# A change to a kernel

A Trainium2 kernel in Tile for eight cores. Each change is traced through the code before it is run; then its result is given, and at the end why.

## The inputs

From the reference program:

~~~python
D_MODEL = 1024
BATCH = 1
SEQ = 1024
DEPTH = 2
CHUNK = 64
N_META = 16
N_MIXERS = 2
EPS = 1e-6
GLA_HEADS = 4
GLA_KEY = D_MODEL // 2
GLA_DK = GLA_KEY // GLA_HEADS
GLA_DV = D_MODEL // GLA_HEADS
GLA_GATE_RANK = 16
GLA_TAU = 16.0
GLA_IN = 2 * GLA_KEY + 2 * D_MODEL
ATT_HEADS = 8
ATT_HEAD_DIM = D_MODEL // ATT_HEADS
KV_LATENT = 256
IDX_HEADS = 8
IDX_DIM = 64
TOPK_MAX = 256
Q_BLOCK = 128
DSA_IN = ATT_HEADS * ATT_HEAD_DIM + KV_LATENT + IDX_HEADS * IDX_DIM + IDX_DIM + IDX_HEADS
REL_BUCKETS = 32
REL_MAX_DIST = 128
D_FF = -(-(8 * D_MODEL) // (3 * 256)) * 256
N_GLA = (DEPTH + 1) // 2
N_DSA = DEPTH // 2
kernel_name = "hybrid_gla_dsa_streaming_trunk"
_drawn_inputs = setup_float32
def setup_float32(seed: int = 0) -> dict:
    key = jax.random.key(0)
    ks = jax.random.split(key, 20)
    nrm = lambda k, shape, fan_in: jax.random.normal(k, shape, jnp.float32) * fan_in ** -0.5
    gain = lambda k, shape: 1.0 + 0.05 * jax.random.normal(k, shape, jnp.float32)
    return {
        "x": jax.random.normal(ks[0], (BATCH, SEQ, D_MODEL), jnp.float32),
        "meta": jax.random.normal(ks[1], (N_META, D_MODEL), jnp.float32),
        "norm_mix": gain(ks[2], (DEPTH, D_MODEL)),
        "norm_ffn": gain(ks[3], (DEPTH, D_MODEL)),
        "norm_final": gain(ks[4], (D_MODEL,)),
        "gla_w_in": nrm(ks[5], (N_GLA, D_MODEL, GLA_IN), D_MODEL),
        "gla_w_a1": nrm(ks[6], (N_GLA, D_MODEL, GLA_GATE_RANK), D_MODEL),
        "gla_w_a2": nrm(ks[7], (N_GLA, GLA_GATE_RANK, GLA_KEY), GLA_GATE_RANK),
        "gla_b_a": 0.1 * jax.random.normal(ks[8], (N_GLA, GLA_KEY), jnp.float32),
        "gla_g_out": gain(ks[9], (N_GLA, D_MODEL)),
        "gla_w_out": nrm(ks[10], (N_GLA, D_MODEL, D_MODEL), D_MODEL),
        "dsa_w_in": nrm(ks[11], (N_DSA, D_MODEL, DSA_IN), D_MODEL),
        "dsa_g_kv": gain(ks[12], (N_DSA, KV_LATENT)),
        "dsa_w_uk": nrm(ks[13], (N_DSA, ATT_HEADS, KV_LATENT, ATT_HEAD_DIM), KV_LATENT),
        "dsa_w_uv": nrm(ks[14], (N_DSA, ATT_HEADS, KV_LATENT, ATT_HEAD_DIM), KV_LATENT),
        "dsa_w_out": nrm(ks[15], (N_DSA, ATT_HEADS * ATT_HEAD_DIM, D_MODEL), ATT_HEADS * ATT_HEAD_DIM),
        "rel_bias": 0.5 * jax.random.normal(ks[16], (REL_BUCKETS, ATT_HEADS), jnp.float32),
        "ffn_w_in": nrm(ks[17], (DEPTH, D_MODEL, 2 * D_FF), D_MODEL),
        "ffn_w_out": nrm(ks[18], (DEPTH, D_FF, D_MODEL), D_FF),
    }
def setup_float32(seed=0):
    import zlib
    import numpy as np
    out = dict(_drawn_inputs(seed))
    spreads = {}
    factors = {'dsa_g_kv': 6.639}
    for name, (base, spread) in spreads.items():
        noise = np.random.default_rng([zlib.crc32(name.encode()), seed]).standard_normal(out[name].shape)
        drawn = base * np.exp(spread * noise) if base else spread * noise
        out[name] = __import__('jax').numpy.asarray(drawn.astype(out[name].dtype))
    for name, factor in factors.items():
        out[name] = (out[name] * factor).astype(out[name].dtype)
    return out
def setup_inputs():
    return {k: jnp.asarray(v).astype(jnp.bfloat16) for k, v in setup_float32(0).items()}
~~~

## The kernel

This version passes the check below. Parts that the changes do not touch are left out, as marked.

~~~python
import ml_dtypes
import numpy as np
import concourse.bass as bass
import concourse.tile as tile
from concourse import mybir
from concourse.replica_groups import get_cc_xor_peer_info
F32 = mybir.dt.float32
F32R = mybir.dt.float32r
BF = mybir.dt.bfloat16
F16 = mybir.dt.float16
AF = mybir.ActivationFunctionType
ALU = mybir.AluOpType
AX = mybir.AxisListType
D = 1024
# ... lines 15 to 17 left out
BIG = 1.0e18
# ... lines 19 to 55 left out
def kernel(tc, ins, outs):
    nc = tc.nc
    V, S, G, T, Y = nc.vector, nc.scalar, nc.gpsimd, nc.tensor, nc.sync
# ... lines 59 to 66 left out
    vhd = V.partition_id() // 2
    gpid = G.partition_id()
# ... lines 69 to 71 left out
    with contextlib.ExitStack() as top:
# ... lines 73 to 75 left out
        dram = top.enter_context(tc.tile_pool(name="dram", bufs=1, space=bass.MemoryType.DRAM))
# ... lines 77 to 81 left out
        def refine(pool, y, m, shape, tg):
            t = pool.tile(shape, F32, name="nt" + tg)
            V.tensor_tensor(t[:], y, y, ALU.mult)
            V.scalar_tensor_tensor(t[:], t[:], -0.5, m, ALU.mult, ALU.mult)
            V.scalar_tensor_tensor(y, t[:], 1.5, y, ALU.add, ALU.mult)
# ... lines 87 to 89 left out
        qch, is_a, is_b = percore[:, 0:1], percore[:, 1:2], percore[:, 2:3]
        identb = ctile([128, 128], BF, "identb")
        identh = ctile([128, 128], F16, "identh")
# ... lines 93 to 101 left out
        for i in range(8):
            G.memset(io8[:, i : i + 1], 255.0 - i)
        hT = wk.tile([128, 8, 2, 66], F32, name="hT")
        with contextlib.ExitStack() as st:
# ... lines 106 to 110 left out
            for t in range(4):
                Y.dma_start(out=xr[:, t, :], in_=x[0, bass.ds(half * 512 + t * 128, 128), :])
# ... lines 113 to 118 left out
            G.dma_start(out=gv2[0:16, :], in_=ins["norm_ffn"].rearrange("a (k p) -> (a k) p", p=128))
            G.dma_start(out=gv2[16:18, :], in_=ins["dsa_g_kv"].rearrange("a (k p) -> (a k) p", p=128))
            G.dma_start(out=gv2[18:20, :], in_=ins["gla_g_out"].rearrange("a (k p) -> (a k) p", p=128))
            w3 = ins["gla_w_in"][0].rearrange("(k p) c -> p k c", p=128)
            wkv = pa.tile([128, 8, 400], BF, name="wkv")
            for b in range(2):
                sl = slice(4 * b, 4 * b + 4)
                Y.dma_start(out=wkv[:, sl, 0:128], in_=w3[:, sl, bass.ds(hd * 128 + 512, 128)])
                Y.dma_start(out=wkv[:, sl, 128:384], in_=w3[:, sl, bass.ds(hd * 256 + 1024, 256)])
# ... lines 128 to 132 left out
            G.dma_start(out=wa2[0:16, :], in_=ins["gla_w_a2"][0])
            G.dma_start(out=wa2[16:17, :], in_=ins["gla_b_a"][:, :])
# ... lines 135 to 138 left out
            G.dma_start(out=rb[:], in_=ins["rel_bias"][:, :])
            G.dma_start(out=ohs[:], in_=oh_d[:, :])
            wq = pa.tile([128, 8, 128], BF, name="wq")
            wr = pa.tile([128, 8, 256], BF, name="wr")
            Y.dma_start(out=wq[:], in_=w3[:, :, bass.ds(hd * 128, 128)])
            Y.dma_start(out=percore[:], in_=per_d[bass.ds(pid, 1), :, :].rearrange("a p c -> (a p) c"))
            Y.dma_start(out=wr[:], in_=w3[:, :, bass.ds(hd * 256 + 2048, 256)])
            xo = pa.tile([128, D], BF, name="xo")
            mo = pa.tile([2, D], BF, name="mo")
            Y.dma_start(out=xo[0:64, :], in_=x[0, bass.ds(pid * 64, 64), :])
            Y.dma_start(out=xo[64:128, :], in_=x[0, bass.ds(pid * 64 + 512, 64), :])
            Y.dma_start(out=mo[:], in_=meta[bass.ds(pid * 2, 2), :])
# ... lines 151 to 153 left out
            V.tensor_copy(identh[:], ident)
# ... lines 155 to 164 left out
            V.tensor_copy(pick[:, 0:1], pick[:, bass.ds(vhd * 2, 1)])
# ... lines 166 to 202 left out
            def square(t):
                n, src = (128, xr[:, t, :]) if t < 4 else (16, mr[:])
                junk = pa2.tile([128, D], F32, name="junk", tag="junk")
                S.activation(junk[0:n, :], src, AF.Square, accum_out=ss[0:n, t : t + 1])
            for ko in range(8):
                tp = ps.tile([128, 528], BF, name="tp", **(dict(tag=f"kv{ko % 4}") if ko % 4 > 1 else dict(tag="a", bufs=2)))
# ... lines 209 to 213 left out
                S.activation(hh[:, ko, :], tp[:], AF.Copy, scale=gT[:, ko : ko + 1])
                V.scalar_tensor_tensor(hl[:, ko, :], tp[:], gT[:, ko : ko + 1], hh[:, ko, :], ALU.mult, ALU.subtract)
# ... lines 216 to 229 left out
            V.tensor_scalar(ms[:], ss[:], 1.0 / D, EPS, ALU.mult, ALU.add)
            S.activation(rs[:], ms[:], AF.Ln)
            S.activation(rs[:], rs[:], AF.Exp, scale=-0.5)
# ... lines 233 to 254 left out
            def v_rows(t):
                S.activation(vsb[:, t, :], kvp[t][:, 128:384], AF.Copy, scale=rs2[:, t : t + 1])
# ... lines 257 to 273 left out
            V.tensor_reduce(msum[0:16, 0, :], mmp[0:16, 0].rearrange("p a w -> p w a"), AX.X, ALU.add)
# ... lines 275 to 280 left out
            for b in range(2):
                V.tensor_scalar(na[:, H[b]], zp[:, H[b]], 0.0, None, ALU.max)
                V.scalar_tensor_tensor(na[:, H[b]], zp[:, H[b]], 0.0, na[:, H[b]], ALU.min, ALU.subtract)
                S.activation(na[:, H[b]], na[:, H[b]], AF.Exp)
# ... lines 285 to 291 left out
            for b in range(2):
                S.activation(na[:, H[b]], na[:, H[b]], AF.Ln, bias=1.0)
            V.tensor_scalar(nm[:], zm[:], 0.0, None, ALU.max)
            V.scalar_tensor_tensor(nm[:], zm[:], 0.0, nm[:], ALU.min, ALU.subtract)
            for b in range(2):
                V.scalar_tensor_tensor(gsb[:, H[b]], zp[:, H[b]], 0.0, na[:, H[b]], ALU.min, ALU.subtract)
            S.activation(nm[:], nm[:], AF.Exp)
            S.activation(nm[:], nm[:], AF.Ln, bias=1.0)
            V.scalar_tensor_tensor(gm[:], zm[:], 0.0, nm[:], ALU.min, ALU.subtract)
# ... lines 301 to 307 left out
            for b in range(2):
                q_mm(b)
                T.matmul(rcp[:, H[b]], umat, gsb[:, H[b]], start=True, stop=True)
                S.activation(
                    ee[:, 2 * b : 2 * b + 2, :].rearrange("p a b -> p (a b)"), rcp[:, H[b]], AF.Exp, scale=1.0 / 16.0
# ... lines 313 to 327 left out
            V.tensor_reduce(msum[:, 1:7, :], mmp[:, 1:7].rearrange("p s a w -> p s w a"), AX.X, ALU.add)
# ... lines 329 to 333 left out
            S.activation(dec[:], totp[:], AF.Exp, scale=1.0 / 16.0)
# ... lines 335 to 338 left out
            smeta = pa.tile([128, 256], F32, name="smeta")
# ... lines 340 to 342 left out
            for c in range(8):
# ... lines 344 to 346 left out
                if c == 0:
                    V.tensor_copy(loc[:, 0, :], kvo)
                    G.tensor_copy(cum[:, 0:1], dec[:, 0:1])
                else:
                    V.scalar_tensor_tensor(state[c], state[c - 1], dec[:, c : c + 1], kvo, ALU.mult, ALU.add)
                    G.tensor_tensor(cum[:, c : c + 1], cum[:, c - 1 : c], dec[:, c : c + 1], ALU.mult)
                if c in (1, 3, 5):
                    q_mm(3 + c // 2)
                if c == 1:
                    rcm = ps.tile([128, 16], F32, name="rcm", tag="a", bufs=2)
                    T.matmul(rcm[:], gm[:], umat[0:16, 0:16], start=True, stop=True)
                    S.activation(kdm[:], rcm[:], AF.Exp, scale=1.0 / 16.0)
# ... lines 359 to 364 left out
                if c == 5:
                    smp = ps.tile([128, 256], F32, name="smp", tag="a", bufs=2)
                    T.matmul(smp[:], mrow[:, 0:128], mrow[:, 128:384], start=True, stop=True)
                    S.copy(smeta[:], smp[:])
            for ko in (6, 7):
                q_mm(ko)
            G.tensor_copy(sfin[:, 256:257], cum[:, 7:8])
            sall = pa.tile([128, 8, 257], F32, name="sall")
            with tc.collective(replica_groups=GROUPS, shared_outs=[sall[:]], sems=1) as cc:
                inc = cc.remote_dma_broadcast_einops(sall[:], sfin[:], remote_sem=cc.sems[0], repeat="R p f -> S p R f")
                cc.wait_inc(cc.sems[0], inc, acquire=[sall[:]])
# ... lines 376 to 384 left out
                o = ps.tile([128, 256], F32, name="rp", tag="m", bufs=2)
                for ko in range(8):
                    for src in (hh, hl):
                        T.matmul(
                            o[:],
                            src[:, ko, t * 128 : (t + 1) * 128],
                            wr[:, ko, :],
                            start=ko == 0 and src is hh,
                            stop=ko == 7 and src is hl,
                        )
                return o
            def r_gate(t, o):
                S.activation(srg[:, t, :], o[:], AF.Silu, scale=rs[:, t : t + 1])
            def residual(k2):
                tp = ps.tile([128, 2, 132], BF, name="tpo", tag="a", bufs=2)
                for k in range(2):
                    ko = 2 * k2 + k
                    T.transpose(tp[:, k, 0:128], xo[:, ko * 128 : (ko + 1) * 128], identb[:])
                    T.transpose(tp[:, k, 128:130], mo[:, ko * 128 : (ko + 1) * 128], identb[0:2, 0:2])
                S.copy(hT[:, 2 * k2 : 2 * k2 + 2, :, 0:64], tp[:, :, 0:128].rearrange("p k (a b) -> p k a b", a=2))
                for a in range(2):
                    V.tensor_copy(hT[:, 2 * k2 : 2 * k2 + 2, a, 64:66], tp[:, :, 128:130])
            rp0 = r_mm(0)
            comb = pa.tile([128, 8, 2, 2, 66], F16, name="comb")
            omp = ps.tile([128, 2, 16], F32, name="omp", tag="a", bufs=2)
            for e in range(2):
                T.matmul(omp[:, e, :], smeta[:, e * 128 : (e + 1) * 128], qm[:], start=True, stop=True)
            omr = pa.tile([128, 2, 16], F32, name="omr")
            omq = pa.tile([128, 2, 16], F32, name="omq")
# ... lines 414 to 419 stand in the diff
                T.matmul(
                    op[c // 2][p0 : p0 + 64, :],
                    qT[:, c * 64 : (c + 1) * 64],
                    state[c],
                    start=True,
                    stop=False,
                    skip_group_check=True,
                )
                if c == 3:
                    osp = ps.tile([128, 16], F32, name="osp", tag="a", bufs=2)
                    for e in range(2):
                        T.matmul(osp[:], onesf[:], omq[:, e, :], start=e == 0, stop=e == 1)
                    mm = pa.tile([128, 16], F32, name="mm")
                    my = pa.tile([128, 1, 16], F32, name="my")
                    V.tensor_scalar(mm[:], osp[:], 1.0 / 256.0, EPS, ALU.mult, ALU.add)
                    S.activation(my[:, 0, :], mm[:], AF.Ln)
# ... lines 436 to 447 stand in the diff
            oy = pa.tile([128, 4], F32, name="oy")
            ot = pa.tile([128, 4], F32, name="ot")
            ojk = pa.tile([128, 256], F32, name="ojk")
            for t in range(4):
                T.matmul(
                    op[t][:], qc[:, t * 128 : (t + 1) * 128], sin[:], start=False, stop=True, skip_group_check=True
                )
                S.activation(ojk[:], op[t][:], AF.Square, accum_out=oss[:, t : t + 1])
            gps2 = ps.tile([128, 20], BF, name="gps2", tag="a", bufs=2)
            T.transpose(gps2[:], gv2[:], identb[0:20, 0:20])
            V.tensor_copy(gT[:, 16:36], gps2[:])
            V.tensor_tensor(om[:], oss[:], rs2n[:, 0:4], ALU.mult)
            S.activation(oy[:], om[:], AF.Ln, bias=epsc[:, 0:1])
            S.activation(oy[:], oy[:], AF.Exp, scale=-0.5)
            act_set("silu_and_others")
            V.tensor_scalar(om[:], om[:], EPS, None, ALU.add)
            V.tensor_tensor(ot[:], oy[:], oy[:], ALU.mult)
            V.tensor_tensor(oy[:], oy[:], rs[:, 0:4], ALU.mult)
            V.scalar_tensor_tensor(ot[:], ot[:], -0.5, om[:], ALU.mult, ALU.mult)
            V.scalar_tensor_tensor(oy[:], ot[:], 1.5, oy[:], ALU.add, ALU.mult)
            def head_gate(t):
                f = pa2.tile([128, 256], F32, name="ogf", tag="ogf", bufs=4)
                V.scalar_tensor_tensor(f[:], op[t][:], oy[:, t : t + 1], srg[:, t, :], ALU.mult, ALU.mult)
                return f
            def flip(t, f):
                tpc = []
                for e in range(2):
                    o = ps.tile([128, 128], F32, name="tpc", **(dict(tag="a", bufs=2) if e else dict(tag=f"kv{t}")))
                    T.transpose(o[:], f[:, e * 128 : (e + 1) * 128], ident)
                    tpc.append(o[:].rearrange("p (s w) -> p s w", w=64))
                for e in range(2):
                    S.activation(comb[:, 2 * t : 2 * t + 2, 0, e, 0:64], tpc[e], AF.Copy, scale=gT[:, 34 + e : 35 + e])
                for e in range(2):
                    hi, lo = [comb[:, 2 * t : 2 * t + 2, a, e, 0:64] for a in range(2)]
                    V.scalar_tensor_tensor(lo, tpc[e], gT[:, 34 + e : 35 + e], hi, ALU.mult, ALU.subtract)
# ... lines 483 to 496 left out
            for e in range(2):
# ... lines 498 to 501 left out
                V.scalar_tensor_tensor(lo, src, g, hi, ALU.mult, ALU.subtract)
# ... lines 503 to 508 left out
            for c in range(5):
                tb = ps.tile([8, 416], F32, name="tb", **(dict(tag="m", bufs=2) if c < 2 else dict(tag=f"kv{c - 2}")))
# ... lines 511 to 515 left out
            G.dma_start(out=tabd[:], in_=tabs[:])
            ogr = wk.tile([128, 8, 264], F16, name="ogr", tag="oh")
# ... lines 518 to 533 left out
        kc = pw2.tile([128, 1040], F32, name="kc")
        bias = pw1.tile([128, 8, 1040], BF, name="bias")
        ukT = pw1.tile([128, 8, 2, 128], BF, name="ukT")
        def load_dsa():
            for r in range(2):
                Y.dma_start(out=wkd[:, :, r * 64 : r * 64 + 64], in_=src[:, :, 1792:1856])
            Y.dma_start(out=wd[:, :, 1280:1864], in_=src[:, :, 1280:1864])
            Y.dma_start(out=wd[:, :, 0:1280], in_=src[:, :, 0:1280])
            Y.dma_start(out=uk[:], in_=ins["dsa_w_uk"][0].rearrange("h (e p) d -> p h e d", p=128))
            Y.dma_start(out=uv[:], in_=ins["dsa_w_uv"][0].rearrange("h (e p) d -> p h e d", p=128))
            Y.dma_start(out=kc[:], in_=kc_d[0:1, :].to_broadcast([128, 1040]))
        def acc_banks(ps, nm):
            t = [ps.tile([128, 512], F32, name=f"{nm}{b}", tag=f"acc{b}") for b in range(3)]
            return t, [
                t[b][:, 0 : n * 132].rearrange("p (a w) -> p a w", a=n) for b, n in enumerate((3, 3, 2))
            ]
        pbc = contextlib.ExitStack()
        psbc = pbc.enter_context(tc.psum_pool(name="psBC", bufs=1))
        accBt, accB = acc_banks(psbc, "accB")
        rv = ogr[:].rearrange("p r (a e w) -> p r a e w", a=2, e=2)
        for m in range(8):
            o = accBt[m // 3][:, (m % 3) * 132 : (m % 3) * 132 + 132]
            for kk in range(8):
                for a in range(2):
                    T.matmul(
                        o,
                        wgo[:, kk, m * 128 : (m + 1) * 128],
                        rv[:, 2 * (kk // 2) : 2 * (kk // 2) + 2, a, kk % 2, :],
                        start=kk == 0 and a == 0,
# ... lines 563 to 569 stand in the diff
            for b, (k0, k1) in enumerate(((0, 3), (3, 6), (6, 8))):
                n = k1 - k0
                if add is not None:
                    V.tensor_tensor(src[:, k0:k1, :], src[:, k0:k1, :], add[b], ALU.add)
                S.activation(sq[:, k0:k1, :], src[:, k0:k1, :], AF.Square)
                G.tensor_tensor(
                    hg[:, k0:k1, :],
                    src[:, k0:k1, :],
                    gT[:, gcol + k0 : gcol + k1].unsqueeze(2).to_broadcast([128, n, ntok]),
                    ALU.mult,
                )
                for k in range(k0, k1):
                    T.matmul(sp[:], onesr[:], sq[:, k, :], start=k == 0, stop=k == 7)
            y = pool.tile([128, ntok], F32, name="y" + tg)
            m = pool.tile([128, ntok], F32, name="m" + tg)
            S.activation(y[:], sp[:], AF.Ln, bias=epsc[:, 0:1], scale=1.0 / D)
            S.activation(y[:], y[:], AF.Exp, scale=-0.5)
            if precise:
                V.tensor_scalar(m[:], sp[:], 1.0 / D, EPS, ALU.mult, ALU.add)
                refine(pool, y[:], m[:], [128, ntok], tg)
            yb = y[:].unsqueeze(1).to_broadcast([128, 2, ntok])
            for k2 in range(4):
                sl = slice(2 * k2, 2 * k2 + 2)
                if precise:
                    V.tensor_tensor(hg[:, sl, :], hg[:, sl, :], yb, ALU.mult)
                    S.copy(hi_out[:, sl, :], hg[:, sl, :])
                    G.tensor_tensor(lo_out[:, sl, :], hg[:, sl, :], hi_out[:, sl, :], ALU.subtract)
# ... lines 597 to 603 stand in the diff
            for b, (k0, k1) in enumerate(((0, 3), (3, 6), (6, 8))):
                n = k1 - k0
                V.tensor_tensor(src[:, k0:k1, :], src[:, k0:k1, :], add[b], ALU.add)
                V.tensor_tensor(
                    hg[:, k0:k1, :],
                    src[:, k0:k1, :],
                    gT[:, gcol + k0 : gcol + k1].unsqueeze(2).to_broadcast([128, n, 132]),
                    ALU.mult,
                )
                S.copy(hi[:, k0:k1, :], hg[:, k0:k1, :])
                S.activation(sq[:, k0:k1, :], src[:, k0:k1, :], AF.Square)
                (G if b < 2 else V).tensor_tensor(lo[:, k0:k1, :], hg[:, k0:k1, :], hi[:, k0:k1, :], ALU.subtract)
            for k in range(8):
                T.matmul(sp[:], onesr[:], sq[:, k, :], start=k == 0, stop=k == 7)
            y = pool.tile([128, 132], F32, name="y" + tg)
            m = pool.tile([128, 132], F32, name="m" + tg)
            S.activation(y[:], sp[:], AF.Ln, bias=epsc[:, 0:1], scale=1.0 / D)
            S.activation(y[:], y[:], AF.Exp, scale=-0.5)
            V.tensor_scalar(m[:], sp[:], 1.0 / D, EPS, ALU.mult, ALU.add)
            refine(pool, y[:], m[:], [128, 132], tg)
            return y, hg
        def ffn_load(i, j, pool=ffp):
            w = pool.tile([128, 8, 2, 256], BF, name="fw", tag="fw")
            src = ins["ffn_w_in"][i].rearrange("(k p) c -> p k c", p=128)
            Y.dma_start(out=w[:, :, 0, :], in_=src[:, :, j * 256 : (j + 1) * 256])
            Y.dma_start(out=w[:, :, 1, :], in_=src[:, :, FF + j * 256 : FF + (j + 1) * 256])
            w2 = pool.tile([128, 2, D], BF, name="fw2", tag="fw2")
            Y.dma_start(
                out=w2[:], in_=ins["ffn_w_out"][i, j * 256 : (j + 1) * 256, :].rearrange("(a p) c -> p a c", p=128)
# ... lines 633 to 641 left out
        ) as ps:
            hh = pc.tile([128, 8, 132], BF, name="hhc")
            hl = pc.tile([128, 8, 132], F16, name="hlc")
# ... lines 645 to 648 left out
            def down(j, hi, lo):
                w2 = fl[j][1]
                for a in range(2):
                    for m in range(8):
                        b = m // 3
                        o = accCt[b][:, (m % 3) * 132 : (m % 3) * 132 + 132]
                        for src in (hi, lo):
# ... lines 656 to 663 left out
                            started.add(b)
            def tables():
                for blk in range(2):
                    off = (960 - 512 * blk) - gpid * 64
                    for c0, w, d in ((0, 1024, 16), (1024, 16, 0)):
                        win = tabd[:, bass.ds(off + d, w + 63)]
                        srcb = bass.AP(
                            tensor=win.tensor, offset=win.offset, ap=[[1, 64], [2080, 8], [1, w]]
                        )
                        G.dma_start(out=bias[blk * 64 : blk * 64 + 64, :, c0 : c0 + w], in_=srcb)
# ... lines 674 to 679 left out
            for j in range(11):
# ... lines 681 to 694 left out
                up = pc2.tile([128, 2, 132], F32, name="up", tag="up")
                V.tensor_tensor(sg[:], gu[0][:], yb, ALU.mult)
                S.activation(sg[:], sg[:], AF.Silu)
                V.tensor_tensor(up[:], gu[1][:], yb, ALU.mult)
                V.tensor_tensor(sg[:], sg[:], up[:], ALU.mult)
                ahi = pc2.tile([128, 2, 132], F16, name="ahi", tag="ahi")
                alo = pc2.tile([128, 2, 132], BF, name="alo", tag="alo")
                S.copy(ahi[:], sg[:])
                V.tensor_tensor(alo[:], sg[:], ahi[:], ALU.subtract)
                pend.append((j, ahi, alo))
                if j == 1:
                    tables()
                if len(pend) > 1:
                    down(*pend.pop(0))
            act_set(LNEXP)
            down(*pend.pop(0))
        oT = wk.tile([128, 8, 128], F16, name="oT")
        wdo = cst.tile([128, 8, D], BF, name="wdo", tag="wo")
        Y.dma_start(out=wdo[:], in_=ins["dsa_w_out"][0].rearrange("(k p) c -> p k c", p=128))
        PIECES = ((0, 512, 0, 64), (512, 512, 66, 64), (1024, 16, 64, 2))
        with contextlib.ExitStack() as st:
            pd = st.enter_context(tc.sbuf_pool(name="pd", bufs=1))
            pdr = tc.alloc_tile_pool(name="pdr", bufs=1, side="right")
            hh = pdr.tile([128, 8, 132], BF, name="hhd")
            hl = pdr.tile([128, 8, 132], F16, name="hld")
            hn = pdr.tile([128, 8, 132], F16, name="hnd")
            hv = [t[:].rearrange("p k (a b) -> p k a b", a=2)[:, :, :, 0:64] for t in (hh, hl, hn)]
            kall = pdr.tile([128, 8, 264], F16, name="kall")
# ... lines 723 to 729 stand in the diff
            pjs = contextlib.ExitStack()
            psJ = pjs.enter_context(tc.psum_pool(name="psJ", bufs=1, side="right"))
            qa = pd.tile([128, 4, 128], F16, name="qa")
            qb = pd.tile([128, 4, 128], F16, name="qb")
            def idx_mm(qp, j, i):
                for ko in range(8):
                    T.matmul(
                        qp[:],
                        wd[:, ko, 1280 + j * 128 : 1408 + j * 128],
                        hv[i][:, ko],
                        start=ko == 0 and i == 0,
                        stop=ko == 7 and i == 1,
                    )
            def idx_new():
                return psJ.tile([128, 2, 64], F32, name="qpi", tag="pj", bufs=2)
            def idx_out(j, qp):
                qf = pd.tile([128, 2, 64], F32, name="qf", tag="qf", bufs=2)
                V.tensor_tensor(qf[:], qp[:], y[:].rearrange("p (a b) -> p a b", a=2)[:, :, 0:64], ALU.mult)
                qpf = qf[:].rearrange("p a b -> p (a b)")
                S.copy(qa[0:64, j, :], qpf[0:64, :])
                S.copy(qb[64:128, j, :], qpf[64:128, :])
                V.tensor_tensor(qa[64:128, j, :], qpf[0:64, :], qa[0:64, j, :], ALU.subtract)
                V.tensor_tensor(qb[0:64, j, :], qpf[64:128, :], qb[64:128, j, :], ALU.subtract)
            pdn = contextlib.ExitStack()
            ps = pdn.enter_context(tc.psum_pool(name="psN", bufs=1))
            pdn.enter_context(
                tc.manual_schedule(
                    engines={mybir.EngineType.PE, mybir.EngineType.Activation, mybir.EngineType.DVE}
                )
            )
            wp2 = ps.tile([128, 512], F32, name="wp2")
# ... lines 761 to 768 stand in the diff
            ty = pd.tile([128, 132], F32, name="tyd")
            banks = [(0, 3), (3, 6), (6, 8)]
            for b, (k0, k1) in enumerate(banks):
                V.tensor_tensor(hT2[:, k0:k1, :], hT2[:, k0:k1, :], accC[b], ALU.add)
                S.activation(sq[:, k0:k1, :], hT2[:, k0:k1, :], AF.Square)
                if b == 0:
                    keep_warm(2)
                for k in range(k0, k1):
                    T.matmul(sp[:], onesr[:], sq[:, k, :], start=k == 0, stop=k == 7)
            def hi_part(b):
                k0, k1 = banks[b]
                S.copy(hh[:, k0:k1, :], hg[:, k0:k1, :])
            def lo_part(b, e):
                k0, k1 = banks[b]
                e.tensor_tensor(hl[:, k0:k1, :], hg[:, k0:k1, :], hh[:, k0:k1, :], ALU.subtract)
            for b, (k0, k1) in enumerate(banks):
                gb = gT[:, 8 + k0 : 8 + k1].unsqueeze(2).to_broadcast([128, k1 - k0, 132])
                V.tensor_tensor(hg[:, k0:k1, :], hT2[:, k0:k1, :], gb, ALU.mult)
            for b in range(3):
                hi_part(b)
            S.activation(y[:], sp[:], AF.Ln, bias=epsc[:, 0:1], scale=1.0 / D)
            S.activation(y[:], y[:], AF.Exp, scale=-0.5)
            lo_part(0, G)
            lo_part(1, V)
            lo_part(2, V)
            V.tensor_scalar(my[:], sp[:], 1.0 / D, EPS, ALU.mult, ALU.add)
            V.tensor_tensor(ty[:], y[:], y[:], ALU.mult)
            V.scalar_tensor_tensor(ty[:], ty[:], -0.5, my[:], ALU.mult, ALU.mult)
            V.scalar_tensor_tensor(y[:], ty[:], 1.5, y[:], ALU.add, ALU.mult)
# ... lines 798 to 812 left out
            ks = pd.tile([128, 2, 132], F16, name="ks")
            ky = pd.tile([128, 132], F32, name="ky")
            V.tensor_tensor(ky[:], kp[:], y[:], ALU.mult)
            S.copy(ks[:, 0, :], ky[:])
            V.tensor_tensor(ks[:, 1, :], ky[:], ks[:, 0, :], ALU.subtract)
# ... lines 818 to 822 left out
            for k2 in range(4):
                sl = slice(2 * k2, 2 * k2 + 2)
                V.tensor_tensor(
                    hn[:, sl, :], hg[:, sl, :], y[:].unsqueeze(1).to_broadcast([128, 2, 132]), ALU.mult
# ... lines 827 to 829 left out
            V.tensor_scalar(negm[:], kc[:], qch, -BIG, ALU.is_gt, ALU.mult)
# ... lines 831 to 834 left out
            ):
# ... lines 836 to 851 left out
                ws = pd.tile([128, 8], F32, name="ws")
                V.tensor_scalar(ws[:], wp[:], 8.0**-0.5 * 0.125 * 2.0**-40, None, ALU.mult)
# ... lines 854 to 863 left out
                csq = pd.tile([128, 2, 132], F32R, name="csq")
                S.activation(csq[:], cpz[:], AF.Square)
                def send_latent():
# ... lines 867 to 869 left out
                    cy = pd.tile([128, 132], F32, name="cy")
                    S.activation(cy[:], cps[:], AF.Ln, bias=epsc[:, 0:1], scale=1.0 / 256.0)
                    S.activation(cy[:], cy[:], AF.Exp, scale=-0.5)
                    cs = pd.tile([128, 2, 132], F16, name="cs")
                    for e in range(2):
                        V.scalar_tensor_tensor(
                            cs[:, e, :], cpz[:, e, :], gT[:, 32 + e : 33 + e], cy[:], ALU.mult, ALU.mult
                        )
                    with tc.collective(replica_groups=GROUPS, shared_outs=[call[:]], sems=1) as cc:
                        inc = cc.remote_dma_broadcast_einops(
                            call[:], cs[:].rearrange("p a w -> p (a w)"), remote_sem=cc.sems[0], repeat="R p f -> S p R f"
                        )
                        cc.wait_inc(cc.sems[0], inc, acquire=[call[:]])
                kv5 = kall[:].rearrange("p r (a w) -> p r a w", a=2)
                for h in range(8):
                    spp = ps.tile([128, 1040], F32, name="spp", tag="sc", bufs=2, padded_shape=[128, 1536])
                    j = h // 2
                    for c0, n, w0, ww in PIECES:
                        T.matmul(
                            spp[:, c0 : c0 + n],
                            (qa, qb)[h % 2][:, j, :],
                            kv5[:, :, 0, w0 : w0 + ww],
                            start=True,
                            stop=False,
                        )
                        T.matmul(
                            spp[:, c0 : c0 + n],
                            (qa, qb)[h % 2][:, j, :],
                            kv5[:, :, 1, w0 : w0 + ww],
# ... lines 899 to 930 stand in the diff
                    for ko in range(8):
                        T.matmul(
                            qp[:], wd[:, ko, h * 128 : (h + 1) * 128], hv[2][:, ko], start=ko == 0, stop=ko == 7
                        )
                    S.copy(qs[:, h, :], qp[:].rearrange("p a b -> p (a b)"))
                scale_scores()
                for h in range(8):
                    qp = psJ.tile([128, 2, 128], F32, name="qpl", tag="pj", bufs=2)
                    for e in range(2):
                        T.matmul(qp[:, e, :], ukT[:, h, e, :], qs[:, h, :], start=True, stop=True)
                    S.activation(qlat[:, :, h, :], qp[:], AF.Copy, scale=128.0**-0.5)
                pdr.release()
                pw2.release()
                pl = st.enter_context(tc.sbuf_pool(name="pl", bufs=1, side="right", reuse_waits="tile"))
                lg = pl.tile([128, 8, 1040], F32, name="lg")
                prs = [pl.tile([128, 1152], F16, name=f"pr{i}") for i in range(3)]
                for pr in prs:
                    G.memset(pr[:, 1040:1152], 0.0)
                mid = [pd.tile([128, 3], F32, name=f"mid{i}") for i in range(2)]
                V.memset(mid[0][:, 0:1], 0.125)
                cnts = pd.tile([128, NR], F32, name="cnts")
                cj = pd.tile([128, 1040], F16, name="cj")
                for i in range(NR):
                    m, m2 = mid[i % 2], mid[(i + 1) % 2]
                    step = 0.25 * 0.5 ** (i + 2)
                    last = step if i == NR - 1 else 0.0
                    G.tensor_scalar(m[:, 1:2], m[:, 0:1], last - step, None, ALU.add)
                    G.tensor_scalar(m[:, 2:3], m[:, 0:1], last + step, None, ALU.add)
# ... lines 959 to 968 stand in the diff
                cnt = pd.tile([128, 1], F32, name="cnt")
                V.tensor_scalar(low[:], cnts[:], 0.0, -1.0e6, ALU.is_ge, ALU.mult)
                V.tensor_tensor_reduce(low[:], low[:], cnts[:], 1.0, -255.5, ALU.add, ALU.max, accum_out=cnt[:])
                V.tensor_scalar(cnt[:], cnt[:], 255.5, 248.0, ALU.add, ALU.max)
                eq = pd.tile([128, 8], F32, name="eq")
# ... lines 974 to 980 stand in the diff
                        for e in range(2):
                            T.matmul(
                                lp[:, c0 : c0 + n],
                                qlat[:, e, h, :],
                                cv5[:, :, e, w0 : w0 + ww],
                                start=e == 0,
                                stop=False,
                            )
                        T.matmul(lp[:, c0 : c0 + n], jb[:], bias[:, h, c0 : c0 + n], start=False, stop=True)
                    S.copy(lg[:, h, :], lp[:])
                cmeta = pd.tile([128, 2, 16], F16, name="cmeta")
                for e in range(2):
                    G.tensor_copy(cmeta[:, e, :].rearrange("p (r w) -> p r w", r=8), cv5[:, :, e, 64:66])
                for b in range(3):
                    kts = range(4 * b, min(4 * b + 4, 9))
                    n = 128 if b < 2 else 16
                    tpc = psJ.tile([128, 4, 2, 128], F16, name="tpk", tag="pj", bufs=2)
                    for e in range(2):
                        if b == 2:
                            T.transpose(tpc[0:16, 0, e, :], cmeta[:, e, :], identh[:])
                            continue
                        for r in range(8):
                            p0 = (r % 2) * 64
                            T.transpose(
                                tpc[p0 : p0 + 64, r // 2, e, :], cv5[:, r, e, 66 * b : 66 * b + 64], identh[:]
                            )
                    S.copy(crow[0:n, 4 * b : 4 * b + len(kts)], tpc[0:n, 0 : len(kts)])
            pjs.close()
            with tc.psum_pool(name="psE", bufs=2) as ps, tc.sbuf_pool(name="pe2", bufs=2) as pe2, tc.manual_schedule(
# ... lines 1010 to 1030 stand in the diff
                    for b in range(3):
                        kts = range(4 * b, min(4 * b + 4, 9))
                        pt = ps.tile([128, 4, 128], F32, name="pt", tag="pt", bufs=6)
                        for kt in kts:
                            T.matmul(
                                pt[:, kt - 4 * b, :], pr[:, kt * 128 : kt * 128 + 128], dg[:], start=True, stop=True
                            )
                        (V.tensor_copy if b == 0 else S.copy)(
                            pts[:, 4 * b : 4 * b + len(kts), :], pt[:, 0 : len(kts), :]
                        )
                    return pts
                def mix(h, pts):
                    up = ps.tile([128, 2, 128], F32, name="upE", tag="up", bufs=1)
                    for e in range(2):
                        for kt in range(9):
                            T.matmul(up[:, e, :], crow[:, kt, e, :], pts[:, kt, :], start=kt == 0, stop=kt == 8)
                    ul = pe2.tile([128, 2, 128], F16, name="ul", tag="ul")
                    S.copy(ul[:], up[:])
                    return ul
                def head(h, ul):
                    ov = ps.tile([128, 128], F32, name="ov", tag="ov", bufs=1)
                    for e in range(2):
                        T.matmul(ov[:], uv[:, h, e, :], ul[:, e, :], start=e == 0, stop=e == 1)
                    V.tensor_copy(oT[:, h, :], ov[:])
                s = [soft(0), soft(1)]
                d = [diag(*s[0])]
                s.append(soft(2))
                tt = turn(0, *d[0])
                d.append(diag(*s[1]))
# ... lines 1060 to 1074 left out
        with contextlib.ExitStack() as st:
# ... lines 1076 to 1080 left out
            for b in range(2):
# ... lines 1082 to 1092 left out
                V.tensor_tensor(
# ... lines 1094 to 1096 left out
                    ALU.add,
                )
            hh = pg.tile([128, 8, 128], F16, name="hhg")
# ... lines 1100 to 1109 left out
            G.memset(oall[:], 0.0)
# ... lines 1111 to 1143 left out
            hg = pg.tile([128, D], F32, name="hgf")
# ... lines 1145 to 1147 left out
            for n in range(2):
# ... lines 1149 to 1153 left out
                V.tensor_tensor(hrow[:, half_n], hrow[:, half_n], acc[n][:], ALU.add)
                S.activation(fsq[:, half_n], hrow[:, half_n], AF.Square, accum_out=fs[:, n : n + 1])
                (V, G)[n].tensor_tensor(hg[:, half_n], hrow[:, half_n], gnf[:, half_n], ALU.mult)
            fm = pg.tile([128, 1], F32, name="fm")
            fy = pg.tile([128, 1], F32, name="fy")
            V.tensor_tensor(fm[:], fs[:, 0:1], fs[:, 1:2], ALU.add)
            S.activation(fy[:], fm[:], AF.Ln, bias=epsc[:, 0:1], scale=1.0 / D)
            S.activation(fy[:], fy[:], AF.Exp, scale=-0.5)
            ob = pg.tile([128, D], BF, name="ob")
            S.activation(ob[:, 0:320], hg[:, 0:320], AF.Copy, scale=fy[:, 0:1])
            V.tensor_scalar(ob[:, 320:D], hg[:, 320:D], fy[:], None, ALU.mult)
# ... lines 1165 to 1196 left out
~~~

## The check

Each version is built for the chip and then run in the instruction-level simulator with its race detector on. The run must end, and the outputs must be finite and agree with the reference within bounds. A version can fail by a data race, a semaphore race, a deadlock, NaN or inf, wrong values, a read of memory that it has not written, or a refusal by the build. The simulator fills memory that was never written with NaN and refuses most reads of bytes that still belong to an earlier tile. Tile gives a tile its slot at its first write; tiles of one tag take their slots in the order in which the code first writes them, while other ready work may be reordered; a deadlock over slots is found when the kernel is built.

## Change 1, to the kernel above

~~~diff
--- before.py
+++ after.py
@@ -414,6 +414,12 @@
             er = pa.tile([128, 2, 16], F32, name="er")
             V.tensor_copy(omr[:], omp[:])
             V.tensor_tensor(omq[:], omr[:], omr[:], ALU.mult)
+            mine = sall[:, bass.ds(vhd * 2, 1), :].rearrange("p a f -> p (a f)")
+            cb = pa.tile([128, 1], F32, name="cb")
+            sin = pa.tile([128, 256], F32, name="sin")
+            V.scalar_tensor_tensor(cb[:], mine[:, 256:257], is_b, is_a, ALU.mult, ALU.add)
+            V.tensor_scalar(sin[:], smeta[:], cb[:], None, ALU.mult)
+            V.scalar_tensor_tensor(sin[:], mine[:, 0:256], is_b, sin[:], ALU.mult, ALU.add)
             op = [ps.tile([128, 256], F32, name=f"op{t}", tag=f"kv{t}") for t in range(4)]
             for c in range(8):
                 p0 = (c % 2) * 64
@@ -436,12 +442,6 @@
                     S.activation(my[:, 0, :], my[:, 0, :], AF.Exp, scale=-0.5)
                     refine(pa, my[:, 0, :], mm[:], [128, 16], "m")
                     V.tensor_tensor(omr[:], omr[:], my[:].to_broadcast([128, 2, 16]), ALU.mult)
-            mine = sall[:, bass.ds(vhd * 2, 1), :].rearrange("p a f -> p (a f)")
-            cb = pa.tile([128, 1], F32, name="cb")
-            sin = pa.tile([128, 256], F32, name="sin")
-            V.scalar_tensor_tensor(cb[:], mine[:, 256:257], is_b, is_a, ALU.mult, ALU.add)
-            V.tensor_scalar(sin[:], smeta[:], cb[:], None, ALU.mult)
-            V.scalar_tensor_tensor(sin[:], mine[:, 0:256], is_b, sin[:], ALU.mult, ALU.add)
             residual(0)
             oss = pa.tile([128, 4], F32, name="oss")
             om = pa.tile([128, 4], F32, name="om")
@@ -563,7 +563,7 @@
                         stop=kk == 7 and a == 1,
                     )
         def norm_T(pool, ps, ps_tag, src, gcol, ntok, precise, hi_out, lo_out, tg, add=None):
-            big = dict(tag="rl", bufs=3) if tg == "d" else {}
+            big = dict(tag="rl", bufs=5) if tg == "d" else {}
             sq = pool.tile([128, 8, ntok], F32R, name="sq" + tg, **big)
             hg = pool.tile([128, 8, ntok], F32, name="hg" + tg, **big)
             sp = ps.tile([128, ntok], F32, name="sp" + tg, tag=ps_tag, bufs=2 if ps_tag == "pj" else 1)
@@ -597,7 +597,7 @@
                 else:
                     V.tensor_tensor(hi_out[:, sl, :], hg[:, sl, :], yb, ALU.mult)
         def norm_raw(pool, ps, src, add, gcol, hi, lo, tg):
-            big = dict(tag="rl", bufs=3) if tg == "d" else {}
+            big = dict(tag="rl", bufs=5) if tg == "d" else {}
             sq = pool.tile([128, 8, 132], F32R, name="sq" + tg, **big)
             hg = pool.tile([128, 8, 132], F32, name="hg" + tg, **big)
             sp = ps.tile([128, 132], F32, name="sp" + tg, tag="sp")
@@ -723,7 +723,6 @@
             call = pd.tile([128, 8, 264], F16, name="call")
             qlat = pd.tile([128, 2, 8, 128], F16, name="qlat")
             sc = pd.tile([128, 1040], F32, name="sc")
-            sc2 = pd.tile([128, 1040], F32, name="sc2")
             crow = pd.tile([128, 9, 2, 128], F16, name="crow")
             G.memset(crow[:, 8], 0.0)
             negm = pd.tile([128, 1040], F32, name="negm")
@@ -761,8 +760,8 @@
             def keep_warm(n):
                 for _ in range(n):
                     T.matmul(wp2[:], identb[:], wd[:, 0, 0:512], start=True, stop=True)
-            sq = pd.tile([128, 8, 132], F32R, name="sqd", tag="rl", bufs=3)
-            hg = pd.tile([128, 8, 132], F32, name="hgd", tag="rl", bufs=3)
+            sq = pd.tile([128, 8, 132], F32R, name="sqd", tag="rl", bufs=5)
+            hg = pd.tile([128, 8, 132], F32, name="hgd", tag="rl", bufs=5)
             sp = ps.tile([128, 132], F32, name="spd")
             y = pd.tile([128, 132], F32, name="yd")
             my = pd.tile([128, 132], F32, name="myd")
@@ -899,32 +898,35 @@
                             start=False,
                             stop=True,
                         )
-                    rl = pd.tile([128, 1040], F32, name="rl", tag="rl", bufs=3)
+                    rl = pd.tile([128, 1040], F32, name="rl", tag="rl", bufs=5)
                     S.activation(rl[:], spp[:], AF.Relu)
                     if h == 0:
                         send_latent()
-                        G.tensor_scalar(sc2[:], rl[:], ws[:, 0:1], None, ALU.mult)
-                        G.tensor_tensor(negm[:], negm[:], sc2[:], ALU.add)
+                    if h in (0, 2, 4):
+                        V.tensor_scalar(rl[:], rl[:], ws[:, h : h + 1], None, ALU.mult)
+                        G.tensor_tensor(negm[:], negm[:], rl[:], ALU.add)
                     elif h == 1:
                         V.tensor_scalar(sc[:], rl[:], ws[:, 1:2], None, ALU.mult)
                     else:
                         V.scalar_tensor_tensor(sc[:], rl[:], ws[:, h : h + 1], sc[:], ALU.mult, ALU.add)
                 cv5 = call[:].rearrange("p r (e w) -> p r e w", e=2)
                 us = pd.tile([128, 1040], F16, name="us")
+                scp = pd.tile([128, 1040], F32, name="scp", tag="rl", bufs=5)
                 lo0 = pd.tile([128, 1], F32, name="lo0")
                 hi0 = pd.tile([128, 1], F32, name="hi0")
                 inv = pd.tile([128, 1], F32, name="inv")
-                off = pd.tile([128, 1], F32, name="off")
+                nlo = pd.tile([128, 1], F32, name="nlo")
                 lo1 = pd.tile([128, 1], F32, name="lo1")
                 V.tensor_tensor_reduce(sc[:], sc[:], negm[:], 1.0, -3.0e38, ALU.add, ALU.max, accum_out=hi0[:])
                 V.tensor_reduce(lo0[:], sc[:, 0:256], AX.X, ALU.min)
-                G.tensor_scalar(lo1[:], lo0[:], -0.5 * BIG, None, ALU.max)
+                G.tensor_scalar(nlo[:], lo0[:], -1.0, None, ALU.mult)
+                G.tensor_scalar(lo1[:], lo0[:], -0.5 * BIG, lo0[:], ALU.max, ALU.subtract)
                 V.tensor_tensor(inv[:], hi0[:], lo0[:], ALU.subtract)
                 V.tensor_scalar(inv[:], inv[:], 1.0e-20, 4.004, ALU.max, ALU.mult)
                 V.reciprocal(inv[:], inv[:])
-                V.scalar_tensor_tensor(off[:], lo0[:], -1.0, inv[:], ALU.mult, ALU.mult)
+                V.tensor_scalar(us[:], sc[:], lo0[:], inv[:], ALU.subtract, ALU.mult)
                 def scale_scores():
-                    S.activation(us[:], sc[:], AF.Relu, bias=off[:, 0:1], scale=inv[:, 0:1])
+                    S.activation(scp[:], sc[:], AF.Identity, bias=nlo[:, 0:1])
                 qs = pd.tile([128, 8, 128], F16, name="qs")
                 for h in range(8):
                     qp = psJ.tile([128, 2, 64], F32, name="qpa", tag="pj", bufs=2)
@@ -959,10 +961,8 @@
                     V.tensor_scalar(cj[:], us[:], m[:, 0:1], -255.5, ALU.is_ge, ALU.add, accum_out=cnts[:, i : i + 1])
                     V.tensor_scalar(m2[:, 0:1], cnts[:, i : i + 1], m[:, 1:2], m[:, 2:3], ALU.max, ALU.min)
                 hib = mid[NR % 2][:, 0:1]
-                above = pd.tile([128, 1040], BF, name="above")
-                V.tensor_scalar(above[:], us[:], hib, -BIG, ALU.is_ge, ALU.mult)
-                tmp = pd.tile([128, 1040], F32, name="tmp", tag="rl", bufs=3)
-                V.tensor_tensor(tmp[:], above[:], sc[:], ALU.add)
+                tmp = pd.tile([128, 1040], F32, name="tmp", tag="rl", bufs=5)
+                V.scalar_tensor_tensor(tmp[:], us[:], hib, scp[:], ALU.is_lt, ALU.mult)
                 m8 = pd.tile([128, 8], F32, name="m8")
                 V.max(m8[:], tmp[:])
                 low = pd.tile([128, NR], F32, name="low")
@@ -974,7 +974,7 @@
                 V.tensor_scalar(eq[:], io8[:], cnt[:], -2.0 * BIG, ALU.not_equal, ALU.mult)
                 thr = pd.tile([128, 1], F32, name="thr")
                 V.tensor_tensor_reduce(eq[:], eq[:], m8[:], 1.0, lo1[:, 0:1], ALU.add, ALU.max, accum_out=thr[:])
-                V.tensor_scalar(negm[:], sc[:], thr[:], -BIG, ALU.is_lt, ALU.mult)
+                V.tensor_scalar(negm[:], scp[:], thr[:], -BIG, ALU.is_lt, ALU.mult)
                 for h in range(8):
                     lp = ps.tile([128, 1040], F32, name="lp", tag="sc", bufs=2, padded_shape=[128, 1536])
                     for c0, n, w0, ww in PIECES:
@@ -1010,21 +1010,19 @@
                 engines={mybir.EngineType.PE, mybir.EngineType.Activation, mybir.EngineType.DVE}
             ):
                 def soft(h):
-                    mx = pe2.tile([128, 1], F32, name="mx", tag="mx")
+                    nmx = pe2.tile([128, 1], F32, name="nmx", tag="nmx")
                     V.tensor_tensor_reduce(
-                        lg[:, h, :], lg[:, h, :], negm[:], 1.0, -3.0e38, ALU.add, ALU.max, accum_out=mx[:]
+                        lg[:, h, :], lg[:, h, :], negm[:], -1.0, 3.0e38, ALU.add, ALU.min, accum_out=nmx[:]
                     )
-                    nmx = pe2.tile([128, 1], F32, name="nmx", tag="nmx")
-                    G.tensor_scalar(nmx[:], mx[:], -1.0, None, ALU.mult)
                     pr = prs[h % 3]
                     sm = pe2.tile([128, 1], F32, name="sm", tag="sm", bufs=4)
-                    S.activation(pr[:, 0:1040], lg[:, h, :], AF.Exp, bias=nmx[:, 0:1], accum_out=sm[:])
+                    S.activation(pr[:, 0:1040], lg[:, h, :], AF.Exp, bias=nmx[:, 0:1], scale=-1.0, accum_out=sm[:])
                     return pr, sm
                 def diag(pr, sm):
-                    ri = pe2.tile([128, 1], F32, name="ri", tag="ri")
+                    dg = pe2.tile([128, 128], F16, name="dgr", tag="dgr", bufs=3)
+                    ri = pe2.tile([128, 1], F32, name="ri", tag="ri", bufs=3)
                     V.reciprocal(ri[:], sm[:])
-                    dg = pe2.tile([128, 128], F16, name="dgr", tag="dgr", bufs=3)
-                    V.tensor_scalar(dg[:], identh[:], ri[:], None, ALU.mult)
+                    G.tensor_scalar(dg[:], identh[:], ri[:], None, ALU.mult)
                     return pr, dg
                 def turn(h, pr, dg):
                     pts = pe2.tile([128, 9, 128], F16, name="ptS", tag="ptS")
~~~

### Trace

1. Hunks in order.
 - `mine`, `cb`, `sin` move from after the `for c in range(8)` loop to before `op`; they read `sall`, `smeta`, `is_a`, `is_b`.
 - `norm_T`, `norm_raw`, `sqd`, `hgd`: tag `rl` goes from 3 to 5 slots.
 - `sc2` [128,1040] F32 is removed.
 - Heads 0, 2, 4 scale `rl` in place on V, and G adds it to `negm`.
 - `scp` (tag `rl`), `nlo` and a shifted `lo1` appear; `us` comes from V without Relu; S writes `scp`.
 - `above` is removed; `tmp` becomes a masked product; the final `negm` compares `scp`.
 - `soft` folds the negation into the reduce; `diag` moves the `dg` scaling to G; `ri` has 3 slots.

2. Moved `sin`. `smeta` is written by `S.copy(smeta[:], smp[:])` at c == 5 of the earlier loop; `sall` has `cc.wait_inc(..., acquire=[sall[:]])` above. Both precede in program order. Could V now wait on the collective while a peer waits on this V? The send reads `sfin`, which precedes the collective and needs nothing from the moved lines, so every core sends before it waits here. The `osp` work of c == 3 merely starts later; `omp` (tag `a`) has already been copied by `V.tensor_copy(omr[:], omp[:])`. No cycle follows.

3. Slots of `rl`. A slot is 8·132·4 = 4224 bytes, holding 1040·4 = 4160. First writes: `sq`, `hg`, rl0, rl1, rl2, rl3, rl4, rl5, rl6, rl7, `scp`, `tmp`. rl3 needs one of the five earlier tiles to be free, such as `sq`: its last reader is the `sp` matmul. rl4 needs another, such as `hg`: its last printed reader is the `hn` product. rl5 needs one more, such as rl0, freed by the G add into `negm`. `scp` needs a free slot, such as that of rl3, freed by its V accumulation. `tmp` needs a free slot too, such as that of rl4, freed by the G add. Does `tmp`'s wait depend on `scp` ending? No: they sit in different slots, and `scale_scores()` is called before `tmp`. No slot cycle.

4. Space. Two more slots add 8448 bytes; `sc2` gives 4160 and `above` 2080 back, net about 2208 bytes. The pool total cannot be formed from the printed lines.

5. Score sum. Trip h = 0: V scales `rl`, G does `negm += rl`. h = 1: `sc = rl*ws1`. h = 2 and 4 go to `negm`; h = 3, 5, 6, 7 accumulate in `sc`. All eight heads count once, and `sc + negm` joins them in the reduce giving `hi0`. The V-to-G dependencies on `rl` and `negm` pass through tiles, so they are tracked. G touches SBUF only.

6. Operands. `G.tensor_scalar(lo1[:], lo0[:], -0.5 * BIG, lo0[:], ALU.max, ALU.subtract)` takes one immediate and one [128,1] F32 scalar. `V.tensor_scalar(us[:], sc[:], lo0[:], inv[:], ...)` takes two F32 pointer scalars; the Trainium skill's page on DVE scalar operands requires one shared dtype, which holds. `nlo` is written by G before S reads it as bias.

7. Threshold algebra, an early row (position 100). Columns 0:256 hold masked keys, so `lo0` = -1e18. Valid `scp` = 1e18, masked 0, `lo1` = 0.5e18. Count 117 is below 256, so the bracket falls; valid `us` ≈ 0.2498 stays above `hib`. `tmp` is 0 everywhere, `thr` = 0.5e18, valid keys are kept and masked keys dropped. This is right.

8. A late row (position 600). All of columns 0:256 are valid, so `lo0` is a real score and 256 keys have `scp` ≥ 0. The 256th largest is therefore ≥ 0, and zeroing the keys above `hib` cannot displace it except by an equal 0. `lo1` = 0 is a valid floor. Masked `scp` = -1e18 stays below `thr`. The ranking is sound.

9. The same late row's `us`. The old line was `S.activation(us[:], sc[:], AF.Relu, ...)`, which turned every negative value to 0 before the store. The new line `(sc - lo0) * inv` has no clamp. A masked key has `sc` = -1e18. `inv` is 1/(4.004·(hi0 - lo0)), and `hi0`, `lo0` are sums of scores carrying `2.0**-40`. Taking a range of only 1e-11 gives `inv` ≈ 2.5e10 and a product near -2.5e28; even a range of 1 gives -2.5e17. `us` is F16, whose largest finite magnitude is 65504. Could a row avoid this? It needs no masked key, or a range above about 3.8e12, which 2^-40 scores do not plausibly reach. Every position from 255 to 1022 has later tokens masked and a finite `lo0`, so an overflow occurs on many rows of most cores.

10. What the overflow does. A conversion to fp16 that does not saturate stores -inf; the Trainium skill does not say that VectorE clamps there. Later readers are `us >= m` and `us < hib`, whose results are finite for -inf, and no line multiplies `us`. So final values would survive, yet an inf has turned up in a written tile on the way, which the check does not allow.

11. `soft`. Does `scale` of -1.0 apply after the add? The call places it as the other reduces place 1.0. Applied to the sum, `lg` = BIG - score for masked keys and -score otherwise; min gives -max, and `Exp` with scale -1 gives exp(score - max). Consistent under that reading. Slots of `nmx`: `soft(2)` waits for exp of `soft(0)`, already issued.

12. `diag`. `ri` is written by V before G reads it; `dg` has three slots as before. `identh` and `ri` are SBUF, legal for G.

13. Weighing. Data movement, slots and threshold algebra close. What remains is step 9: with Relu gone, masked scores near -1e28 go into F16 `us` on every schedule. Whether the conversion saturates or an intermediate -inf is tolerated is the only escape. The forecast is an inf on the way, met at the `us` write, with a pass as the main alternative.

Verdict before the run: it produces NaN or inf (chance of passing: 37 in 100).

### Result

The version produced NaN or inf.

~~~text
concourse.bass_interp.WorkerFailure: Worker process crashed during simulation: 2 (exit code 1), 4 (exit code 1), 5 (exit code 1), 6 (exit code 1)
Worker 2 raised bass_rust.NonfiniteError: us_2720 has 24576 nonfinite elements, 18.461538461538463%
(The other workers' errors are in this exception's `raised`, and on stderr.)
~~~

## Trying a fix

Step 9 found it: `us` lost its clamp, so masked scores overflow F16. Worker 2's 24576 elements are 18.46 percent of 128·1040, or 64 rows of 384 keys, likely one row block's masked keys. Clamping `scp` times `inv` in F32 before the store mends it, leaving `scp` unclamped for ranking.

~~~diff
--- before.py
+++ after.py
@@ -925,7 +925,7 @@
                 V.tensor_scalar(inv[:], inv[:], 1.0e-20, 4.004, ALU.max, ALU.mult)
                 V.reciprocal(inv[:], inv[:])
-                V.tensor_scalar(us[:], sc[:], lo0[:], inv[:], ALU.subtract, ALU.mult)
                 def scale_scores():
                     S.activation(scp[:], sc[:], AF.Identity, bias=nlo[:, 0:1])
+                    V.tensor_scalar(us[:], scp[:], inv[:], 0.0, ALU.mult, ALU.max)
                 qs = pd.tile([128, 8, 128], F16, name="qs")
                 for h in range(8):
~~~

The F32 product stays below 2.5e37 in magnitude because `inv` is at most about 2.5e19, and the max turns every masked value into 0 before the F16 store. All thresholds compared with `us` are positive, so counts stand. V now waits for S at `scp`, before the bisection and without a cycle; no bytes are added. The remaining risk is a hidden fault in `soft`, mainly its reduce scale of -1.0. A pass is likely. Chance of passing: 87 in 100.

The patched version passed the check.

The pass confirms that a clamp before the F16 store of `us` cures the fault; the patched version was not run on a chip. `us` stays on V. Given up is the early write: V now waits for S to write `scp`. An `AF.Relu` of `scp` with scale `inv` on S should also do (not run). That the counted rows form one block is a guess at the left-out mask tables.

## Why change 1 failed

A clamp inside an activation is part of what keeps a narrow store finite. `-BIG` enters `sc` through `negm`, and in rows whose first 256 columns are all visible `lo0` is an ordinary score, so nothing cancels it. The old `AF.Relu` removed these negatives before the store. The printed check lists NaN or inf as a failure, and the message shows that this covers an intermediate tile.

On a chip only the checker objects: the printed readers of `us` merely compare it (`ALU.is_ge`, `ALU.is_lt`), and -inf compares like 0 against the positive thresholds (not run).

The trace in hindsight. Step 9 decided it: the lost clamp, the -1e18 score and the F16 limit, with sums that recount correctly. Step 10 took an intermediate inf to be forbidden, though the printed check asks only for finite outputs and names NaN or inf as a failure; step 13 left open whether the conversion saturates and whether such an inf is tolerated. The message settles both for the simulator.

Steps 7 and 9 guess a token-by-token mask: "Every position from 255 to 1022 has later tokens masked". The values of `kc` and `qch` are left out, and 24576 = 64·384 suits a mask by whole chunks better; the finding does not depend on it. Step 11 guessed the order of scale and add in the reduce; that hunk stands in the patched version, which passed. Step 4 left the space total open, and the build went through.

To carry over. When a fused activation is replaced by plain arithmetic, check what its clamp did to masked sentinel values before a narrow store: here the Relu kept -1e18 times a large reciprocal out of an fp16 tile.
